# A change to a kernel

A Trainium2 kernel in Tile for eight cores. Each change is traced through the code before it is run; then its result is given, and at the end why.

## The inputs

From the reference program:

~~~python
D_MODEL = 2048
BATCH = 1
SEQ = 512
DEPTH = 1
CHUNK = 64
LEFT_CHUNKS = 8
BAND = LEFT_CHUNKS + 1
MIX_WIDTH = D_MODEL
ATTN_WIDTH = MIX_WIDTH // 2
POOL_WIDTH = MIX_WIDTH - ATTN_WIDTH
HEAD_DIM = 128
N_HEADS = ATTN_WIDTH // HEAD_DIM
REL_CLIP = 128
POOL_WINDOWS = (2, 4, 8, 16)
N_POOL_GROUPS = len(POOL_WINDOWS)
POOL_GROUP = POOL_WIDTH // N_POOL_GROUPS
IN_WIDTH = 3 * ATTN_WIDTH + POOL_WIDTH
D_FF = 5632
CONV_WIDTH = 3
NORM_EPS = 1e-6
kernel_name = "hybrid_chunked_attn_multiscale_pool_convffn"
_drawn_inputs = setup_float32
def setup_float32(seed: int = 0) -> dict:
    key = jax.random.key(0)
    ks = jax.random.split(key, 16)
    f32 = jnp.float32
    nrm = lambda k, shape, s: jax.random.normal(k, shape, f32) * s
    gain = lambda k, n: 1.0 + 0.02 * jax.random.normal(k, (DEPTH, n), f32)
    return {
        "x": nrm(ks[0], (BATCH, SEQ, D_MODEL), 1.0),
        "pre_mix_g": gain(ks[1], D_MODEL),
        "w_in": nrm(ks[2], (DEPTH, D_MODEL, IN_WIDTH), D_MODEL ** -0.5),
        "rel_bias": nrm(ks[3], (DEPTH, N_HEADS, 2 * REL_CLIP + 1), 0.1),
        "pool_w": nrm(ks[4], (DEPTH, N_POOL_GROUPS, POOL_GROUP, POOL_GROUP), POOL_GROUP ** -0.5),
        "pool_scale": gain(ks[5], POOL_WIDTH),
        "w_o": nrm(ks[6], (DEPTH, MIX_WIDTH, D_MODEL), MIX_WIDTH ** -0.5),
        "post_mix_g": gain(ks[7], D_MODEL),
        "pre_ffn_g": gain(ks[8], D_MODEL),
        "w_up": nrm(ks[9], (DEPTH, D_MODEL, 2 * D_FF), D_MODEL ** -0.5),
        "conv_w": nrm(ks[10], (DEPTH, CONV_WIDTH, 2 * D_FF), CONV_WIDTH ** -0.5),
        "conv_b": nrm(ks[11], (DEPTH, 2 * D_FF), 0.01),
        "w_down": nrm(ks[12], (DEPTH, D_FF, D_MODEL), D_FF ** -0.5),
        "post_ffn_g": gain(ks[13], D_MODEL),
    }
def setup_float32(seed=0):
    import zlib
    import numpy as np
    out = dict(_drawn_inputs(seed))
    spreads = {}
    factors = {'pre_mix_g': 3.249,
     'rel_bias': 5.425,
     'pool_scale': 3.342,
     'post_mix_g': 3.428,
     'pre_ffn_g': 3.434,
     'conv_b': 6.831,
     'post_ffn_g': 4.813}
    for name, (base, spread) in spreads.items():
        noise = np.random.default_rng([zlib.crc32(name.encode()), seed]).standard_normal(out[name].shape)
        drawn = base * np.exp(spread * noise) if base else spread * noise
        out[name] = __import__('jax').numpy.asarray(drawn.astype(out[name].dtype))
    for name, factor in factors.items():
        out[name] = (out[name] * factor).astype(out[name].dtype)
    return out
def setup_inputs():
    return {k: jnp.asarray(v).astype(jnp.bfloat16) for k, v in setup_float32(0).items()}
~~~

## The kernel

This version passes the check below.

~~~python
import concourse.bass as bass
from concourse import mybir
from concourse.masks import make_identity
AF = mybir.ActivationFunctionType
OP = mybir.AluOpType
BF = mybir.dt.bfloat16
F32 = mybir.dt.float32
I32 = mybir.dt.int32
AX = mybir.AxisListType.X
GROUPS = [list(range(8))]
NT = 4
T = 128
D = 2048
FF = 5632
FC = 704
EPS = 1e-6
def input_shard_spec():
    c8 = ("core_a", "core_b", "hbm")
    return {
        "rel_bias": (None, c8, None),
        "w_o": (None, None, c8),
        "w_down": (None, None, c8),
        "post_mix_g": (None, c8),
        "pre_ffn_g": (None, c8),
        "post_ffn_g": (None, c8),
    }
def kernel(tc, ins, outs):
    nc = tc.nc
    out = outs[0]
    x = ins["x"]
    from contextlib import ExitStack
    with ExitStack() as es:
        cst = es.enter_context(tc.sbuf_pool(name="cst", bufs=1))
        wk = es.enter_context(tc.sbuf_pool(name="wk", bufs=2))
        dram = es.enter_context(tc.tile_pool(name="dram", bufs=1, space=bass.MemoryType.DRAM))
        pp = es.enter_context(tc.psum_pool(name="pp", bufs=1))
        def ps(tag, bufs, dt=F32, n=512):
            return pp.tile([128, n], dt, name=tag, tag=tag, bufs=bufs)
        from concourse.mybir import EngineType as ET
        es.enter_context(tc.manual_schedule(engines={ET.PE, ET.Activation, ET.DVE, ET.Pool, ET.SP}))
        xq = cst.tile([128, 4, 2, 128], BF, name="xq")
        xqT = cst.tile([128, 4, 2, T], BF, name="xqT")
        xall = [cst.tile([128, 8, 2, T], BF, name=f"xall{c}", tag=f"xall{c}") for c in range(4)]
        ssq = cst.tile([128, 1], F32, name="ssq")
        ssall = cst.tile([128, 8, 1], F32, name="ssall")
        dss4 = cst.tile([128, NT], F32, name="dss4")
        rstd4 = cst.tile([128, NT], F32, name="rstd4")
        gate = cst.tile([1, 4], BF, name="gate")
        win = [cst.tile([128, 8, 4, 128], BF, name=f"win{h}", tag=f"win{h}") for h in range(2)]
        xoa = cst.tile([128, NT, 256], BF, name="xoa")
        xo = [xoa[:, t, :] for t in range(NT)]
        wo = cst.tile([128, 16, 256], BF, name="wo")
        wop = cst.tile([128, 8, 256], BF, name="wop", tag="wop")
        pwr = cst.tile([128, 8, 256], BF, name="pwr", tag="pwr")
        pwt = cst.tile([128, 8, 256], BF, name="pwt", tag="pwt")
        wupa = cst.tile([128, 16, 2, 256], BF, name="wupa")
        wupb = cst.tile([128, 16, 2, 448], BF, name="wupb")
        wdn = cst.tile([128, 44, 256], BF, name="wdn")
        ga_r = cst.tile([8, 128], BF, name="ga_r")
        gb_r = cst.tile([10, 128], BF, name="gb_r")
        cr = cst.tile([8, FC], BF, name="cr")
        g1b = cst.tile([128, 256], BF, name="g1b")
        g3b = cst.tile([128, 256], BF, name="g3b")
        bx = cst.tile([1, 512], BF, name="bx")
        hk = cst.tile([128, 256], BF, name="hk")
        bxd = dram.tile([1, 512], BF, name="bxd")
        dss = [dss4[:, t:t + 1] for t in range(NT)]
        zs = [cst.tile([128, 512], BF, name=f"z{t}") for t in range(NT)]
        qTs = [cst.tile([128, T], BF, name=f"qT{t}") for t in range(NT)]
        kT = cst.tile([128, NT * T], BF, name="kT")
        apT = [cst.tile([128, 2, T], BF, name=f"apT{t}") for t in range(NT)]
        apall = [cst.tile([128, 8, 2, T], BF, name=f"apall{t}", tag=f"x{t}") for t in range(NT)]
        wuph = cst.tile([128, 16, 2, 64], BF, name="wuph", tag="xall0")
        st = [cst.tile([128, 3], F32, name=f"st{t}") for t in range(NT)]
        stall = [cst.tile([128, 9, 3], F32, name=f"stall{t}") for t in range(NT)]
        mgs = [cst.tile([128, 256], F32, name=f"mg{t}") for t in range(NT)]
        h2s = [cst.tile([128, 2, T + 2], BF, name=f"h2s{t}") for t in range(NT)]
        h2all = [cst.tile([128, 8, 2, T + 2], BF, name=f"h2all{t}", tag="xall2" if t == 2 else f"h2all{t}") for t in range(NT)]
        lag_i = cst.tile([128, 2, 128], I32, name="lag_i", tag="x2_0")
        pos_i = cst.tile([128, 128], I32, name="pos_i", tag="x2_1")
        x2 = [cst.tile([128, 256], F32, name=f"x2_{t}", tag=f"x2_{t}") for t in range(NT)]
        acts = [cst.tile([128, 5, T], BF, name=f"acts{t}") for t in range(NT)]
        acth = [cst.tile([64, T], BF, name=f"acth{t}") for t in range(NT)]
        acta = [cst.tile([128, 8, 2, T], BF, name=f"acta{t}", tag=("pwr", "pwt", "wop", "xall3")[t]) for t in range(NT)]
        actb = [cst.tile([128, 8, 3, T], BF, name=f"actb{t}", tag=f"win{t % 2}") for t in range(NT)]
        acthall = [cst.tile([128, 8, T], BF, name=f"acthall{t}", tag=f"acthall{t % 2}") for t in range(NT)]
        s2 = [cst.tile([128, 1], F32, name=f"s2_{t}") for t in range(NT)]
        s2all = [cst.tile([128, 9, 1], F32, name=f"s2all{t}") for t in range(NT)]
        osl = [cst.tile([128, 256], BF, name=f"osl{t}") for t in range(NT)]
        oall = [cst.tile([128, 8, 256], BF, name=f"oall{t}", tag=f"x{t}") for t in range(NT)]
        ident = cst.tile([128, 128], BF, name="ident")
        anti = cst.tile([128, 128], BF, name="anti")
        ones = cst.tile([1, 128], BF, name="ones")
        m1 = cst.tile([1, 128], BF, name="m1")
        m2 = cst.tile([1, 128], BF, name="m2")
        mhalf = cst.tile([128, NT], F32, name="mhalf")
        band = cst.tile([128, 3, 128], BF, name="band")
        gaT = cst.tile([128, 8], F32, name="gaT")
        gbT = cst.tile([128, 10], F32, name="gbT")
        prT = cst.tile([128, 40], F32, name="prT")
        prH = cst.tile([128, 4], F32, name="prH")
        rstds = [rstd4[:, t:t + 1] for t in range(NT)]
        warm = cst.tile([1, 8], F32, name="warm")
        pwsrc = ins["pool_w"][0].rearrange("g (h p) d -> p (g h) d", p=128)
        for b in range(2):
            nc.scalar.dma_start(out=pwr[:, b * 4:b * 4 + 4, :], in_=pwsrc[:, b * 4:b * 4 + 4, :])
        pid = nc.sync.partition_id()
        nc.sync.dma_start(out=xq[:], in_=x[0, :, :].rearrange("t (c h e p) -> t c h (e p)", c=4, h=2, e=2)[
            bass.ds((pid // 2) * T, T), :, bass.ds(pid % 2, 1), :].rearrange("t c h (e p) -> t c (h e) p", e=2))
        nc.sync.dma_start(out=ga_r[:], in_=ins["pre_mix_g"][0, :].rearrange("(c h e p) -> h c e p", c=4, h=2, e=2)[
            bass.ds(pid % 2, 1), :, :, :].rearrange("h c e p -> (h c) e p"))
        wsrc = ins["w_in"][0, :, :].rearrange("(k p) (s c) -> p k s c", p=128, s=4)
        for k0, k1 in ((0, 4), (4, 8), (8, 12), (12, 14), (14, 16)):
            for s in range(4):
                nc.sync.dma_start(out=win[k0 // 8][:, k0 % 8:k0 % 8 + k1 - k0, s, :],
                                  in_=wsrc[:, k0:k1, s, bass.ds(pid * 128, 128)])
            if k0 == 0:
                nc.sync.dma_start(out=gb_r[0:2, :], in_=ins["pre_ffn_g"][0, :].rearrange("(k p) -> k p", p=128))
                nc.sync.dma_start(out=gb_r[2:10, :], in_=ins["pool_scale"][0, :].rearrange("(k p) -> k p", p=128))
                nc.sync.dma_start(out=cr[0:6, :], in_=ins["conv_w"][0].rearrange("t (v c) -> (t v) c", v=2)[:, bass.ds(pid * FC, FC)])
                nc.sync.dma_start(out=cr[6:8, :], in_=ins["conv_b"][0].rearrange("(v c) -> v c", v=2)[:, bass.ds(pid * FC, FC)])
        wosrc = ins["w_o"][0].rearrange("(k p) c -> p k c", p=128)
        for k0 in (8, 12, 0, 4):
            nc.sync.dma_start(out=wo[:, k0:k0 + 4, :], in_=wosrc[:, k0:k0 + 4, :])
        nc.sync.dma_start(out=xoa[:], in_=x[0, :, :].rearrange("(t p) c -> p t c", p=T)[:, :, bass.ds(pid * 256, 256)])
        nc.sync.dma_start(out=g1b[:], in_=ins["post_mix_g"][0:1, :].broadcast_to([128, 256]))
        late = []
        def load(out, in_, depth=3):
            d = nc.sync.dma_start(out=out, in_=in_)
            if len(late) >= depth:
                tc.add_manual_dep(d.ins, late[-depth].ins.name,
                                  mybir.DependencyInfo(mybir.DependencyClass.Sync, mybir.DependencyReason.DATA),
                                  reason="keep the DMA queue short")
            late.append(d)
        usrc = ins["w_up"][0].rearrange("(k p) (v c) -> p k v c", p=128, v=2)
        def load_wupa(i):
            k0, v = i // 2 * 4, i % 2
            load(wupa[:, k0:k0 + 4, v, :], usrc[:, k0:k0 + 4, v, bass.ds(pid * FC, 256)], min(max(len(late), 1), 3))
        for i in range(5):
            load_wupa(i)
        def load_wup():
            late.clear()
            late.append(R["ap0"])
            for i in range(5, 8):
                load_wupa(i)
            for k0 in range(0, 16, 2):
                for v in range(2):
                    load(wupb[:, k0:k0 + 2, v, :], usrc[:, k0:k0 + 2, v, bass.ds(pid * FC + 256, 448)])
        wds = ins["w_down"][0]
        wdr = wds.rearrange("(r f) c -> r f c", r=8)
        def load_wdn():
            load(g3b[:], ins["post_ffn_g"][0:1, :].broadcast_to([128, 256]))
            for r in range(8):
                load(wdn[:, r * 5:(r + 1) * 5, :], wdr[r, 0:640, :].rearrange("(j p) c -> p j c", p=128))
            for h in range(2):
                load(wdn[h * 64:(h + 1) * 64, 40:44, :],
                     wds.rearrange("(q h f) c -> h f q c", q=4, h=2)[h, 640:704, :, :])
        make_identity(nc, ident[:])
        nc.scalar.dma_start(out=bx[0:1, 0:257], in_=ins["rel_bias"][0, :, :])
        nc.vector.memset(warm[:], 0.0)
        nc.scalar.activation(out=warm[:, 0:1], in_=warm[:, 1:2], func=AF.Exp)
        def toeplitz():
            nc.gpsimd.memset(anti[:], 0.0)
            nc.gpsimd.affine_select(out=anti[:], in_=anti[:], compare_op=OP.not_equal, fill=1.0, base=-127,
                                    pattern=[[1, 128]], channel_multiplier=1)
            nc.gpsimd.tensor_copy(out=bx[0:1, 257:512], in_=bx[0:1, 256:257].broadcast_to([1, 255]))
            nc.gpsimd.iota(lag_i[:], pattern=[[128, 2], [1, 128]], base=0, channel_multiplier=-1)
            nc.gpsimd.iota(pos_i[:], pattern=[[1, 128]], base=1, channel_multiplier=0)
        def hankel():
            nc.scalar.dma_start(out=bxd[:], in_=bx[:])
            bxa = bxd[:]
            nc.scalar.dma_start(out=hk[:], in_=bass.AP(bxa.tensor, bxa.offset + 1, [[1, 128], [1, 256]]))
        nc.vector.memset(mhalf[:], -0.5)
        nc.vector.memset(ones[:], 1.0)
        nc.vector.memset(m1[:], 0.0)
        nc.vector.memset(m1[:, 0:64], 1.0)
        nc.vector.memset(m2[:], 0.0)
        nc.vector.memset(m2[:, 64:128], -1e30)
        nc.vector.memset(h2s[0][:, :, 0:2], 0.0)
        wtab = wk.tile([128, 4], F32, name="wtab", bufs=1)
        for g, w in enumerate((2, 4, 8, 16)):
            nc.vector.memset(wtab[:, g:g + 1], float(w))
        for t in range(NT):
            nc.vector.memset(stall[t][:, 8, :], 0.0)
            nc.vector.memset(stall[t][:, 8, 0:1], EPS)
            nc.vector.memset(s2all[t][:, 8, :], EPS)
        pid_v = nc.vector.partition_id()
        def bands():
            wv = wk.tile([128, 1], F32, name="wv", bufs=1)
            wr = wk.tile([128, 1], F32, name="wr", bufs=1)
            lag = mgs[0][:].rearrange("p (b f) -> p b f", b=2)
            msk = mgs[1][:].rearrange("p (b f) -> p b f", b=2)
            pos = mgs[2][:, 0:128]
            nc.vector.tensor_copy(out=wv[:], in_=wtab[:, bass.ds(pid_v // 2, 1)])
            nc.vector.reciprocal(out=wr[:], in_=wv[:])
            nc.vector.tensor_copy(out=lag, in_=lag_i[:])
            nc.vector.tensor_copy(out=pos, in_=pos_i[:])
            nc.vector.tensor_scalar(out=msk, in0=lag, scalar1=wv[:], scalar2=None, op0=OP.is_lt)
            nc.vector.scalar_tensor_tensor(out=msk, in0=lag, scalar=0.0, in1=msk, op0=OP.is_ge, op1=OP.mult)
            nc.vector.tensor_scalar(out=pos, in0=pos, scalar1=wv[:], scalar2=None, op0=OP.min)
            nc.vector.reciprocal(out=pos, in_=pos)
            nc.vector.tensor_tensor(out=pos, in0=pos, in1=msk[:, 0, :], op=OP.mult)
            nc.vector.tensor_tensor(out=band[:, 0, :], in0=pos, in1=ident[:], op=OP.subtract)
            nc.vector.scalar_tensor_tensor(out=band[:, 1, :], in0=msk[:, 0, :], scalar=wr[:], in1=ident[:],
                                           op0=OP.mult, op1=OP.subtract)
            nc.vector.tensor_scalar(out=band[:, 2, :], in0=msk[:, 1, :], scalar1=wr[:], scalar2=None, op0=OP.mult)
        def rsqrt(y, v):
            nc.gpsimd.tensor_tensor(out=y, in0=v, in1=mhalf[:, 0:y.shape[-1]], op=OP.pow)
        class Sends:
            def __init__(self, stream, outs_):
                self.es = ExitStack()
                self.cc = self.es.enter_context(tc.collective(replica_groups=GROUPS, sems=len(outs_), stream=stream,
                                                              shared_outs=[d for o in outs_ for d in o]))
                self.free = list(self.cc.sems)
            def send(self, *pairs):
                sem = self.free.pop(0)
                tot = 0
                for d, s, p in pairs:
                    tot += self.cc.remote_dma_broadcast_einops(d, s, remote_sem=sem, repeat=p)
                self.cc.wait_inc(sem, tot, acquire=[d for d, _, _ in pairs])
            def close(self):
                assert not self.free
                self.es.close()
        ops = []
        rings = {"tr": 2, "big": 4, "acc": 2, "cv": 4, "gel": 2}
        def op(eng, dur, fn, need=(), make=(), take=None, free=(), lat=0.0, fifo=None):
            ops.append(dict(eng=eng, dur=dur, fn=fn, need=list(need), make=list(make), take=take, free=list(free), lat=lat,
                            fifo=fifo))
        patience = {"PE": 0.4}
        def plan(known):
            done = {k: (v, None) for k, v in known.items()}
            free_at = {"PE": 22.0, "DVE": 15.0}
            taken = {r: [] for r in rings}
            taken["big"] = [("z", t) for t in range(4)]
            freed = {}
            holders = {}
            for o in ops:
                for f in o["free"]:
                    holders[f] = holders.get(f, 0) + 1
            left = list(range(len(ops)))
            order = []
            while left:
                first = {}
                queues = set()
                for n in left:
                    o = ops[n]
                    if o["fifo"] in queues:
                        continue
                    if o["fifo"]:
                        queues.add(o["fifo"])
                    e = o["eng"]
                    t0 = free_at.get(e, 0.0)
                    ok = True
                    for k in o["need"]:
                        if k not in done:
                            ok = False
                            break
                        tk, ek = done[k]
                        t0 = max(t0, tk + (0.0 if ek is None else 0.1 if ek == e else 0.2))
                    if not ok:
                        continue
                    if o["take"]:
                        q = taken[o["take"][0]]
                        d = rings[o["take"][0]]
                        if len(q) >= d:
                            if q[-d] not in freed:
                                continue
                            t0 = max(t0, freed[q[-d]] + 0.2)
                    if e not in first or t0 < first[e][0] - patience.get(e, 0.15):
                        first[e] = (t0, n)
                best = min(first.values()) if first else None
                assert best is not None, [ops[n]["need"] for n in left[:4]]
                t0, n = best
                o = ops[n]
                free_at[o["eng"]] = t0 + o["dur"]
                if o["take"]:
                    taken[o["take"][0]].append(o["take"][1])
                for f in o["free"]:
                    holders[f] -= 1
                    if not holders[f]:
                        freed[f] = t0 + o["dur"]
                for k in o["make"]:
                    done[k] = (t0 + o["dur"] + o["lat"], o["eng"])
                left.remove(n)
                order.append((t0, n))
            return [ops[n] for _, n in order]
        R = {}
        def open_block(name, outs_, need):
            def f():
                R[name] = Sends(name, outs_)
            op("Pool", 0.7, f, need, [name])
        def net(block, key, data, need, pairs):
            op("Pool", 0.15, lambda: R[block].send(*pairs), list(need) + [block], [(key, "sent")], lat=0.5)
            op("DMA", data, None, [(key, "sent")], [key], lat=0.25)
        def net_loads(name, n, dur, gate, depth=3):
            for i in range(n):
                op("DMA", dur, None, [gate if i < depth else (name, i - depth)], [(name, i)] + ([name] if i == n - 1 else []),
                   lat=1.7)
        junka = cst.tile([128, 256], BF, name="junka")
        junkb = cst.tile([128, 256], BF, name="junkb")
        prs = [cst.tile([128, (t + 1) * T], BF, name=f"pr{t}") for t in range(NT)]
        pTs = [cst.tile([128, (t + 1) * T], BF, name=f"pT{t}") for t in range(NT)]
        def small(name, n=1):
            return [cst.tile([128, n], F32, name=f"{name}{t}") for t in range(NT)]
        nmx, ssum, sm, r1, qq, v2, r2, sm2, r3 = (small("nmx"), small("ssum"), small("sm", 3), small("r1"), small("qq"),
                                                  small("v2"), small("r2"), small("sm2"), small("r3"))
        h2 = [cst.tile([128, 256], BF, name=f"h2_{t}") for t in range(2)]
        def sumsq():
            nc.scalar.activation(out=wdn[:, 0:4, :].rearrange("p k c -> p (k c)"),
                                 in_=xq[:].rearrange("p c e f -> p (c e f)"), func=AF.Square, scale=float(D) ** -0.5,
                                 accum_out=ssq[:])
        def x_pe(hh):
            tp = R["tx", hh] = ps("tr", 2, BF, 1024)
            for i in range(4):
                nc.tensor.transpose(tp[:, i * 128:(i + 1) * 128], xq[:, hh * 2 + i // 2, i % 2, :], ident[:])
        def x_ev(hh):
            nc.vector.tensor_tensor(out=xqT[:, hh * 2:hh * 2 + 2, :, :].rearrange("p c e f -> p (c e) f"),
                                    in0=R["tx", hh][:, 0:512].rearrange("p (k f) -> p k f", k=4),
                                    in1=gaT[:, hh * 4:(hh + 1) * 4].unsqueeze(2).broadcast_to([128, 4, 128]),
                                    op=OP.mult)
        def x_send(c):
            R["a"].send((xall[c][:], xqT[:, c, :, :], "R p e f -> S p R e f"))
        def x_stats():
            nc.vector.tensor_reduce(out=dss4[:], in_=ssall[:].rearrange("p (t h) s -> p t (h s)", h=2), axis=AX, op=OP.add)
            nc.vector.tensor_scalar(out=dss4[:], in0=dss4[:], scalar1=EPS, scalar2=None, op0=OP.add)
        def zmm(t, ks):
            if ks[0] == 0:
                R["z", t] = ps("big", 4)
            zp = R["z", t]
            for k in ks:
                c, h, e = k // 4, (k // 2) % 2, k % 2
                nc.tensor.matmul(zp[:], lhsT=xall[c][:, 2 * t + h, e, :],
                                 rhs=win[k // 8][:, k % 8, :, :].rearrange("p s c -> p (s c)"),
                                 start=(k == 0), stop=(k == 15))
        def zevac(t):
            nc.scalar.activation(out=zs[t][:], in_=R["z", t][:], func=AF.Copy, scale=rstds[t])
        def qk_pe(t):
            tq = R["qk", t] = ps("tr", 2, BF, 1024)
            nc.tensor.transpose(tq[:, 0:128], zs[t][:, 0:128], ident[:])
            nc.tensor.transpose(tq[:, 128:256], zs[t][:, 128:256], ident[:])
        def qk_ev(t):
            tq = R["qk", t]
            nc.vector.tensor_scalar(out=qTs[t][:], in0=tq[:, 0:128], scalar1=128.0 ** -0.5, scalar2=None, op0=OP.mult)
            nc.vector.tensor_copy(out=kT[:, t * T:(t + 1) * T], in_=tq[:, 128:256])
        def scores(t):
            n = (t + 1) * T
            sp = R["sp", t] = ps("big", 4)
            nc.tensor.matmul(sp[:, 0:n], lhsT=qTs[t][:], rhs=kT[:, 0:n], start=True, stop=False)
            if t >= 1:
                nc.tensor.matmul(sp[:, (t - 1) * T:t * T], lhsT=hk[:, 128:256], rhs=anti[:], start=False, stop=False)
            if t >= 2:
                nc.tensor.matmul(sp[:, 0:(t - 1) * T], lhsT=ones[:], rhs=bx[0:1, 256:256 + (t - 1) * T],
                                 start=False, stop=False)
            nc.tensor.matmul(sp[:, t * T:n], lhsT=m1[:], rhs=m2[:], start=False, stop=False)
            nc.tensor.matmul(sp[:, t * T:n], lhsT=hk[:, 0:128], rhs=anti[:], start=False, stop=True)
        def rowmax(t):
            nc.vector.reduce_max(out=nmx[t][:], in_=R["sp", t][:, 0:(t + 1) * T], axis=AX, negate=True)
        def expo(t):
            nc.scalar.activation(out=prs[t][:], in_=R["sp", t][:, 0:(t + 1) * T], func=AF.Exp, bias=nmx[t][:],
                                 accum_out=ssum[t][:])
        def normp(t):
            nc.vector.reciprocal(out=ssum[t][:], in_=ssum[t][:])
            nc.vector.tensor_scalar(out=prs[t][:], in0=prs[t][:], scalar1=ssum[t][:], scalar2=None, op0=OP.mult)
        def pt_pe(t):
            tp = R["pt", t] = ps("tr", 2, BF, 1024)
            for j in range(t + 1):
                nc.tensor.transpose(tp[:, j * T:(j + 1) * T], prs[t][:, j * T:(j + 1) * T], ident[:])
        def pt_ev(t):
            nc.vector.tensor_copy(out=pTs[t][:], in_=R["pt", t][:, 0:(t + 1) * T])
        def pv(t):
            o = R["pv", t] = ps("acc", 2)
            for j in range(t + 1):
                nc.tensor.matmul(o[:, 0:128], lhsT=zs[j][:, 256:384], rhs=pTs[t][:, j * T:(j + 1) * T],
                                 start=(j == 0), stop=(j == t))
        def pv_ev(t):
            R[f"ap{t}"] = nc.scalar.copy(out=apT[t][:, 0, :], in_=R["pv", t][:, 0:128])
        def pool_pe(t):
            o = R["pl", t] = ps("acc", 2)
            nc.tensor.matmul(o[:, 0:T], lhsT=zs[t][:, 384:512], rhs=band[:, 0 if t == 0 else 1, :], start=True,
                             stop=(t == 0))
            if t:
                nc.tensor.matmul(o[:, 0:T], lhsT=zs[t - 1][:, 384:512], rhs=band[:, 2, :], start=False, stop=True)
        def pool_ev(t):
            nc.scalar.copy(out=apT[t][:, 1, :], in_=R["pl", t][:, 0:T])
        def params_pe():
            tp = R["par"] = ps("tr", 2, BF, 1024)
            for j in range(5):
                nc.tensor.transpose(tp[:, j * 8:(j + 1) * 8], cr[:, j * 128:(j + 1) * 128], ident[0:8, 0:8])
            nc.tensor.transpose(tp[0:64, 40:48], cr[:, 640:704], ident[0:8, 0:8])
            nc.tensor.transpose(tp[:, 48:58], gb_r[:], ident[0:10, 0:10])
        def params_ev():
            tp = R["par"]
            nc.vector.tensor_copy(out=gbT[:], in_=tp[:, 48:58])
            nc.vector.tensor_copy(out=prT[:], in_=tp[:, 0:40])
            hv = tp[0:64, 40:48].rearrange("p (i v) -> p i v", v=2)
            for v in range(2):
                nc.vector.tensor_copy(out=prH[v * 64:(v + 1) * 64, :], in_=hv[:, :, v])
        def pwt_pe(i):
            tp = R["pw", i] = ps("acc", 2, BF, 1024)
            for q in range(4):
                b = i * 4 + q
                for h in range(2):
                    nc.tensor.transpose(tp[:, q * 256 + h * 128:q * 256 + (h + 1) * 128],
                                        pwr[:, (b // 2) * 2 + h, (b % 2) * 128:(b % 2 + 1) * 128], ident[:])
        def pwt_ev(i, qs):
            for q in qs:
                b = i * 4 + q
                nc.scalar.activation(out=pwt[:, b, :], in_=R["pw", i][:, q * 256:(q + 1) * 256], func=AF.Copy,
                                     scale=gbT[:, 2 + b:3 + b])
        def wop_pe(g):
            o = R["wop", g] = ps("big", 4)
            for h in range(2):
                for dh in range(2):
                    nc.tensor.matmul(o[:, h * 256:(h + 1) * 256], lhsT=pwt[:, g * 2 + dh, h * 128:(h + 1) * 128],
                                     rhs=wo[:, 8 + g * 2 + dh, :], start=(dh == 0), stop=(dh == 1))
        def wop_ev(g):
            nc.vector.tensor_copy(out=wop[:, g * 2:g * 2 + 2, :], in_=R["wop", g][:].rearrange("p (h c) -> p h c", h=2))
        def mix(t, i):
            if i == 0:
                R["mix", t] = ps("acc", 2)
            mp = R["mix", t]
            for r in range(4 * i, 4 * i + 4):
                nc.tensor.matmul(mp[:, 0:256], lhsT=apall[t][:, r, 0, :], rhs=wo[:, r, :], start=(r == 0), stop=False)
                nc.tensor.matmul(mp[:, 0:256], lhsT=apall[t][:, r, 1, :], rhs=wop[:, r, :], start=False, stop=(r == 7))
        def m_sq(t):
            nc.scalar.activation(out=junka[:], in_=R["mix", t][:, 0:256], func=AF.Square, scale=float(D) ** -0.5,
                                 accum_out=st[t][:, 0:1])
        def m_g(t):
            nc.vector.tensor_tensor(out=mgs[t][:], in0=R["mix", t][:, 0:256], in1=g1b[:], op=OP.mult)
        def m_x(t):
            nc.vector.scalar_tensor_tensor(out=junkb[:], in0=mgs[t][:], scalar=2.0 / D, in1=xo[t], op0=OP.mult,
                                           op1=OP.mult, accum_out=st[t][:, 1:2])
        def m_gsq(t):
            nc.scalar.activation(out=junka[:], in_=mgs[t][:], func=AF.Square, scale=float(D) ** -0.5,
                                 accum_out=st[t][:, 2:3])
        def stsum(t):
            nc.vector.tensor_reduce(out=sm[t][:], in_=stall[t][:].rearrange("p r s -> p s r"), axis=AX, op=OP.add)
        def norm_a(t):
            nc.vector.reciprocal(out=qq[t][:], in_=sm[t][:, 0:1])
            nc.vector.tensor_scalar(out=qq[t][:], in0=sm[t][:, 2:3], scalar1=qq[t][:], scalar2=dss[t], op0=OP.mult,
                                    op1=OP.add)
        def norm_b(t):
            nc.gpsimd.tensor_scalar(out=v2[t][:], in0=sm[t][:, 1:2], scalar1=r1[t][:], scalar2=qq[t][:], op0=OP.mult,
                                    op1=OP.add)
            rsqrt(r2[t][:], v2[t][:])
        def resid(t):
            nc.vector.scalar_tensor_tensor(out=x2[t][:], in0=mgs[t][:], scalar=r1[t][:], in1=xo[t], op0=OP.mult,
                                           op1=OP.add)
        def h2calc(t):
            nc.scalar.activation(out=h2[t % 2][:], in_=x2[t][:], func=AF.Copy, scale=r2[t][:])
        def h2_pe(t):
            tp = R["h2", t] = ps("tr", 2, BF, 1024)
            for j in range(2):
                nc.tensor.transpose(tp[:, j * 128:(j + 1) * 128], h2[t % 2][:, j * 128:(j + 1) * 128], ident[:])
        def h2_ev0(t):
            nc.scalar.activation(out=h2s[t][:, 0, 2:T + 2], in_=R["h2", t][:, 0:128], func=AF.Copy, scale=gbT[:, 0:1])
        def h2_ev1(t):
            nc.vector.tensor_scalar(out=h2s[t][:, 1, 2:T + 2], in0=R["h2", t][:, 128:256], scalar1=gbT[:, 1:2],
                                    scalar2=None, op0=OP.mult)
            if t:
                nc.vector.tensor_copy(out=h2s[t][:, :, 0:2], in_=h2s[t - 1][:, :, T:T + 2])
        def up_mm(t, j, v):
            u = R["u", t, j, v] = ps("big", 4)
            hv = h2all[t][:].rearrange("p r j f -> p (r j) f")
            for k in range(16):
                if j == 5:
                    w = wuph[:, k, :, :].rearrange("p v c -> p (v c)")
                elif j < 2:
                    w = wupa[:, k, v, j * 128:(j + 1) * 128]
                else:
                    w = wupb[:, k, v, (j - 2) * 128:(j - 1) * 128]
                nc.tensor.matmul(u[:, 0:T + 2], lhsT=w, rhs=hv[:, k, :], start=(k == 0), stop=(k == 15))
        def pcol(j, v, i):
            return prH[:, i:i + 1] if j == 5 else prT[:, j * 8 + i * 2 + v:j * 8 + i * 2 + v + 1]
        def conv_a(t, j, v):
            c = R["c", t, j, v] = wk.tile([128, T], F32, name="cv", bufs=4)
            nc.scalar.activation(out=c[:], in_=R["u", t, j, v][:, 2:T + 2], func=AF.Identity, scale=pcol(j, v, 2),
                                 bias=pcol(j, v, 3))
        def conv_v(t, j, v):
            c, u = R["c", t, j, v], R["u", t, j, v]
            for i in (1, 0):
                nc.vector.scalar_tensor_tensor(out=c[:], in0=u[:, i:T + i], scalar=pcol(j, v, i), in1=c[:], op0=OP.mult,
                                               op1=OP.add)
        def gelu(t, j):
            n = 64 if j == 5 else 128
            g = R["g", t, j] = wk.tile([128, T], F32, name="gel", bufs=2)
            nc.scalar.activation(out=g[0:n, :], in_=R["c", t, j, 0][0:n, :], func=AF.Gelu_apprx_tanh)
            if j == 5:
                vv = R["vv", t] = wk.tile([64, T], F32, name="vvh", bufs=2)
                nc.scalar.copy(out=vv[:], in_=R["c", t, 5, 0][64:128, :])
        def glu(t, j):
            g = R["g", t, j]
            if j == 5:
                nc.vector.tensor_tensor(out=acth[t][:], in0=g[0:64, :], in1=R["vv", t][:], op=OP.mult)
            else:
                nc.vector.tensor_tensor(out=acts[t][:, j, :], in0=g[:], in1=R["c", t, j, 1][:], op=OP.mult)
        def act_outs(t):
            return [[actb[t][:], acthall[t][0:64, :, :]]]
        def o_outs(t):
            return [[s2all[t][:, 0:8, :]], [oall[t][:]]]
        def merge_half(t):
            nc.vector.tensor_copy(out=acthall[t][64:128, 0::2, :], in_=acthall[t][0:64, 1::2, :])
        def down_a(t):
            yp = R["y", t] = ps("acc", 2)
            for r in range(8):
                for j in range(2):
                    nc.tensor.matmul(yp[:, 0:256], lhsT=acta[t][:, r, j, :], rhs=wdn[:, r * 5 + j, :],
                                     start=(r == 0 and j == 0), stop=False)
        def down_b(t):
            yp = R["y", t]
            for r in range(8):
                for j in range(2, 5):
                    nc.tensor.matmul(yp[:, 0:256], lhsT=actb[t][:, r, j - 2, :], rhs=wdn[:, r * 5 + j, :], start=False,
                                     stop=False)
            for q in range(4):
                nc.tensor.matmul(yp[:, 0:256], lhsT=acthall[t][:, 2 * q, :], rhs=wdn[:, 40 + q, :], start=False,
                                 stop=(q == 3))
        def y_sq(t):
            R["ysq", t] = nc.scalar.activation(out=junka[:], in_=R["y", t][:, 0:256], func=AF.Square,
                                               scale=float(D) ** -0.5, accum_out=s2[t][:])
        def y_g(t):
            nc.vector.tensor_tensor(out=mgs[t][:], in0=R["y", t][:, 0:256], in1=g3b[:], op=OP.mult)
        def y_sum(t):
            nc.vector.tensor_reduce(out=sm2[t][:], in_=s2all[t][:].rearrange("p r s -> p s r"), axis=AX, op=OP.add)
        def y_out(t):
            nc.vector.scalar_tensor_tensor(out=osl[t][:], in0=mgs[t][:], scalar=r3[t][:], in1=x2[t][:], op0=OP.mult,
                                           op1=OP.add)
        def store(t):
            d = nc.sync.dma_start(out=out[0, t * T:(t + 1) * T, :], in_=oall[t][:].rearrange("p r f -> p (r f)"))
            if t == 2:
                tc.add_manual_dep(d.ins, R["ysq", 3].ins.name,
                                  mybir.DependencyInfo(mybir.DependencyClass.Sync, mybir.DependencyReason.DATA),
                                  reason="let the last statistics pass first")
        def store_half(t, h):
            (nc.scalar if h else nc.sync).dma_start(out=out[0, t * T + h * 64:t * T + (h + 1) * 64, :],
                                                    in_=oall[t][h * 64:(h + 1) * 64, :, :].rearrange("p r f -> p (r f)"))
        R["a"] = Sends("a", [[xall[0][:]], [xall[1][:]], [ssall[:]], [xall[2][:]], [xall[3][:]]]
                       + [[apall[t][:]] for t in range(NT)] + [[stall[t][:, 0:8, :]] for t in range(NT)]
                       + [[h2all[t][:]] for t in range(2)])
        wp = ps("acc", 2)
        def keep_warm(n):
            for _ in range(n):
                nc.tensor.matmul(wp[:, 0:128], lhsT=ident[:], rhs=ident[:], start=True, stop=True)
        keep_warm(28)
        tp = ps("tr", 2, BF, 1024)
        nc.tensor.transpose(tp[:, 0:8], ga_r[:], ident[0:8, 0:8])
        nc.vector.tensor_copy(out=gaT[:], in_=tp[:, 0:8])
        sumsq()
        for hh in range(2):
            x_pe(hh)
            x_ev(hh)
        keep_warm(40)
        toeplitz()
        x_send(0)
        x_send(1)
        R["a"].send((ssall[:], ssq[:], "R p s -> S p R s"))
        hankel()
        nc.gpsimd.tensor_copy(out=gate[:, 0:1], in_=win[0][0:1, 4, 0, 0:1])
        x_send(2)
        x_stats()
        rsqrt(rstd4[:], dss4[:])
        nc.gpsimd.tensor_copy(out=gate[:, 1:2], in_=win[1][0:1, 0, 0, 0:1])
        x_send(3)
        bands()
        for k0, k1 in ((0, 4), (4, 8), (8, 12)):
            for t in range(NT):
                zmm(t, range(k0, k1))
        def close_block(name, need, make):
            op("Pool", 0.0, lambda: R[name].close(), need, [make])
        def attention(t):
            n = t + 1
            op("Activation", 0.58, lambda: zevac(t), [("z", t)], [("zs", t)], free=[("z", t)])
            op("PE", 0.14, lambda: pool_pe(t), [("zs", i) for i in range(max(t - 1, 0), n)], [("pl", t)],
               take=("acc", ("pl", t)))
            op("Activation", 0.17, lambda: pool_ev(t), [("pl", t)], [("app", t)], free=[("pl", t)])
            op("PE", 0.14, lambda: qk_pe(t), [("zs", t)], [("tq", t)], take=("tr", ("tq", t)))
            op("DVE", 0.27, lambda: qk_ev(t), [("tq", t)], [("qk", t)], free=[("tq", t)])
            op("PE", 0.2 + 0.1 * n, lambda: scores(t), [("qk", i) for i in range(n)], [("sp", t)],
               take=("big", ("sp", t)))
            op("DVE", 0.08 + 0.13 * n, lambda: rowmax(t), [("sp", t)], [("nmx", t)])
            op("Activation", 0.24 + 0.11 * n, lambda: expo(t), [("nmx", t)], [("pr", t)], free=[("sp", t)])
            op("DVE", 0.34 + 0.04 * n, lambda: normp(t), [("pr", t)], [("prn", t)])
            op("PE", 0.07 * n, lambda: pt_pe(t), [("prn", t)], [("tpt", t)], take=("tr", ("tpt", t)))
            op("DVE", 0.07 + 0.067 * n, lambda: pt_ev(t), [("tpt", t)], [("pT", t)], free=[("tpt", t)])
            op("PE", 0.07 * n, lambda: pv(t), [("pT", t)], [("pv", t)], take=("acc", ("pv", t)))
            op("Activation", 0.17, lambda: pv_ev(t), [("pv", t)], [("ap", t)], free=[("pv", t)])
        def wop_prep():
            op("PE", 0.2, params_pe, ["cr"], ["tpar"], take=("tr", "tpar"))
            op("DVE", 0.35, params_ev, ["tpar"], ["par"], free=["tpar"])
            for i in range(2):
                op("PE", 0.53, lambda i=i: pwt_pe(i), ["pw"], [("tpw", i)], take=("acc", ("tpw", i)))
                for q in range(4):
                    op("Activation", 0.37, lambda i=i, q=q: pwt_ev(i, (q,)), [("tpw", i), "par"], [("pwt", i, q)],
                       free=[("tpw", i)] if q == 3 else ())
            for g in range(4):
                op("PE", 0.54, lambda g=g: wop_pe(g), ["wop", ("pwt", g // 2, 2 * (g % 2)), ("pwt", g // 2, 2 * (g % 2) + 1)],
                   [("wp", g)], take=("big", ("wp", g)))
                op("DVE", 0.61, lambda g=g: wop_ev(g), [("wp", g)], [("wope", g)], free=[("wp", g)])
        def mixer(t):
            op("PE", 1.06, lambda: mix(t, 0), [("apall", t), "wo"] + [("wope", g) for g in range(2)], [("mix0", t)],
               take=("acc", ("mix", t)))
            op("PE", 1.06, lambda: mix(t, 1), [("mix0", t)] + [("wope", g) for g in range(2, 4)], [("mix", t)])
            op("DVE", 0.36, lambda: m_g(t), [("mix", t)], [("mg", t)], free=[("mix", t)])
            op("Activation", 0.36, lambda: m_sq(t), [("mix", t)], [("sa", t)], free=[("mix", t)])
            op("DVE", 0.4, lambda: m_x(t), [("mg", t)], [("sb", t)])
            op("Activation", 0.41, lambda: m_gsq(t), [("mg", t)], [("sc", t)])
            net("a", ("st", t), 0.05, [("sa", t), ("sb", t), ("sc", t)],
                [(stall[t][:, 0:8, :], st[t][:], "R p s -> S p R s")])
            op("DVE", 0.12, lambda: stsum(t), [("st", t)], [("sm", t)])
            op("Pool", 0.51, lambda: rsqrt(r1[t][:], sm[t][:, 0:1]), [("sm", t)], [("r1", t)])
            op("DVE", 0.45, lambda: norm_a(t), [("sm", t)], [("qq", t)])
            op("Pool", 1.0, lambda: norm_b(t), [("r1", t), ("qq", t)], [("r2", t)])
            op("DVE", 0.42, lambda: resid(t), [("r1", t)], [("x2", t)])
            op("Activation", 0.32, lambda: h2calc(t), [("x2", t), ("r2", t)] + ([("h2_", t - 2)] if t >= 2 else []), [("h2", t)])
            op("PE", 0.14, lambda: h2_pe(t), [("h2", t)], [("h2_", t)], take=("tr", ("h2_", t)))
            op("Activation", 0.26, lambda: h2_ev0(t), [("h2_", t)], [("h2a", t)], free=[("h2_", t)])
            op("DVE", 0.3, lambda: h2_ev1(t), [("h2_", t)] + ([("h2a", t - 1), ("h2b", t - 1)] if t else []),
               [("h2b", t)], free=[("h2_", t)])
            net("a" if t < 2 else "b", ("h2all", t), 1.48, [("h2a", t), ("h2b", t)], [(h2all[t][:], h2s[t][:], "R p j f -> S p R j f")])
        def send_ap(t):
            net("a", ("apall", t), 1.46, [("ap", t), ("app", t)], [(apall[t][:], apT[t][:], "R p j f -> S p R j f")])
        def up(t, js):
            for j in js:
                w = "wupa" if j < 2 else "wuph" if j == 5 else "wupb"
                vs = (0,) if j == 5 else (0, 1)
                for v in vs:
                    op("PE", 1.09, lambda j=j, v=v: up_mm(t, j, v), [("h2all", t), w], [("u", t, j, v)],
                       take=("big", ("u", t, j, v)), fifo="up")
                    op("Activation", 0.34, lambda j=j, v=v: conv_a(t, j, v), [("u", t, j, v)], [("ca", t, j, v)],
                       take=("cv", ("c", t, j, v)), fifo="cv")
                    op("DVE", 0.55, lambda j=j, v=v: conv_v(t, j, v), [("ca", t, j, v)], [("c", t, j, v)],
                       free=[("u", t, j, v)])
                op("Activation", 0.5 if j == 5 else 0.3, lambda j=j: gelu(t, j), [("c", t, j, v) for v in vs] + ["gelu"],
                   [("g", t, j)], take=("gel", ("g", t, j)), fifo="gel", free=[("c", t, j, 0)])
                op("DVE", 0.27, lambda j=j: glu(t, j), [("g", t, j)], [("act", t, j)],
                   free=[("g", t, j)] + ([("c", t, j, 1)] if j < 5 else []))
        def send_a(B, t):
            net(B, ("acta", t), 1.5, [("act", t, 0), ("act", t, 1)], [(acta[t][:], acts[t][:, 0:2, :], "R p j f -> S p R j f")])
        def send_b(B, t):
            net(B, ("actb", t), 2.6, [("act", t, j) for j in range(2, 6)],
                [(actb[t][:], acts[t][:, 2:5, :], "R p j f -> S p R j f"),
                 (acthall[t][0:64, :, :], acth[t][:], "R p f -> S p R f")])
            op("DVE", 0.35, lambda: merge_half(t), [("actb", t)], [("acth", t)])
        def down(B, t):
            op("PE", 2.11, lambda: down_a(t), [("acta", t), "wdn"], [("ya", t)], take=("acc", ("y", t)))
            op("PE", 3.7, lambda: down_b(t), [("ya", t), ("actb", t), ("acth", t)], [("y", t)])
            op("Activation", 0.36, lambda: y_sq(t), [("y", t)], [("s2", t)], free=[("y", t)])
            op("DVE", 0.4, lambda: y_g(t), [("y", t)], [("yg", t)], free=[("y", t)])
            net(B, ("s2all", t), 0.05, [("s2", t)], [(s2all[t][:, 0:8, :], s2[t][:], "R p s -> S p R s")])
        def finish(B, t):
            op("DVE", 0.12, lambda: y_sum(t), [("s2all", t)], [("sm2", t)])
            op("Pool", 0.51, lambda: rsqrt(r3[t][:], sm2[t][:]), [("sm2", t)], [("r3", t)])
            op("DVE", 0.4, lambda: y_out(t), [("r3", t), ("yg", t)], [("o", t)])
            if t < 3:
                net(B, ("oall", t), 1.46, [("o", t)], [(oall[t][:], osl[t][:], "R p f -> S p R f")])
                op("SP", 0.5, lambda: store(t), [("oall", t)] + ([("s2", 3)] if t == 2 else []), [("done", t)])
            else:
                for h in range(2):
                    net(B, ("oall", t, h), 0.73, [("o", t)], [(oall[t][h * 64:(h + 1) * 64, :, :],
                                                              osl[t][h * 64:(h + 1) * 64, :], "R p f -> S p R f")])
                    op("Activation" if h else "SP", 0.5, lambda h=h: store_half(t, h), [("oall", t, h)], [("done", t, h)])
        for t in range(NT):
            op("PE", 1.06, lambda t=t: zmm(t, range(12, 16)), ["w15"], [("z", t)])
        for t in range(3):
            attention(t)
            send_ap(t)
            if t == 0:
                wop_prep()
        mixer(0)
        attention(3)
        send_ap(3)
        mixer(1)
        mixer(2)
        op("Activation", 1.4, lambda: nc.scalar.activation(out=warm[:, 0:1], in_=warm[:, 1:2], func=AF.Gelu_apprx_tanh),
           [("pr", 3)], ["gelu"])
        op("SP", 0.1, load_wup, [("ap", 0)], ["wupl"])
        op("SP", 0.1, load_wdn, ["wupl"], ["wdnl"])
        net_loads("wupa", 3, 0.78, "wupl")
        net_loads("wupb", 16, 0.69, "wupa")
        net_loads("wdn", 11, 0.98, "wupb")
        mixer(3)
        close_block("a", [("apall", t) for t in range(NT)]
                    + [("st", t) for t in range(NT)] + [("h2all", t) for t in range(2)], "a.")
        open_block("b", [[h2all[2][:]], [h2all[3][:]]], ["a."] + [("z", t) for t in range(NT)])
        up(0, (0, 1))
        for t in (1, 2):
            up(t, (0, 1))
        close_block("b", [("h2all", 2), ("h2all", 3)], "b.")
        open_block("c", [[acta[t][:]] for t in range(NT)] + act_outs(0) + act_outs(1) + o_outs(0),
                   ["b.", ("mix", 3)] + [("z", t) for t in range(NT)])
        for t in range(3):
            send_a("c", t)
        up(0, (2, 3, 4))
        op("DVE", 0.62, lambda: nc.vector.tensor_copy(out=wuph[:], in_=wupb[:, :, :, 384:448]), ["wupb", ("z", 3)], ["wuph"])
        up(0, (5,))
        send_b("c", 0)
        up(3, (0, 1))
        send_a("c", 3)
        up(1, (2, 3, 4, 5))
        send_b("c", 1)
        down("c", 0)
        finish("c", 0)
        up(2, (2, 3, 4, 5))
        close_block("c", [("oall", 0), ("actb", 1), ("acta", 3)], "c.")
        open_block("d", act_outs(2) + o_outs(1), ["c.", ("y", 0)])
        send_b("d", 2)
        down("d", 1)
        finish("d", 1)
        up(3, (2, 3, 4, 5))
        close_block("d", [("oall", 1), ("actb", 2)], "d.")
        open_block("e", act_outs(3) + o_outs(2) + o_outs(3) + [[]], ["d.", ("y", 1), ("mix", 3)])
        send_b("e", 3)
        down("e", 2)
        finish("e", 2)
        down("e", 3)
        finish("e", 3)
        close_block("e", [("oall", 2), ("oall", 3, 0), ("oall", 3, 1)], "e.")
        known = {"a": 5.0, "w15": 22.0, "cr": 11.0, "pw": 5.0, "wop": 24.9, "wo": 26.5}
        for o in plan(known):
            if o["fn"]:
                o["fn"]()
~~~

## The check

Each version is built for the chip and then run in the instruction-level simulator with its race detector on. The run must end, and the outputs must be finite and agree with the reference within bounds. A version can fail by a data race, a semaphore race, a deadlock, NaN or inf, wrong values, a read of memory that it has not written, or a refusal by the build. The simulator fills memory that was never written with NaN and refuses most reads of bytes that still belong to an earlier tile. Tile gives a tile its slot at its first write; tiles of one tag take their slots in the order in which the code first writes them, while other ready work may be reordered; a deadlock over slots is found when the kernel is built.

## Change 1, to the kernel above

~~~diff
--- before.py
+++ after.py
@@ -14,6 +14,28 @@
 FF = 5632
 FC = 704
 EPS = 1e-6
+ORDER = (
+    19, 0, 20, 1, 4, 7, 5, 39, 3, 8, 6, 9, 88, 2, 10, 11, 21, 12, 54, 13, 42, 22, 26, 14, 43, 25, 28, 15, 91, 57,
+    16, 44, 24, 58, 17, 142, 30, 143, 144, 45, 23, 33, 92, 29, 89, 59, 18, 34, 90, 46, 37, 60, 27, 31, 47, 61, 146,
+    38, 48, 40, 35, 49, 41, 145, 32, 50, 55, 93, 51, 36, 56, 52, 69, 94, 147, 62, 95, 53, 63, 70, 141, 64, 96, 148,
+    65, 71, 97, 72, 73, 149, 74, 103, 98, 66, 150, 75, 67, 99, 76, 104, 68, 100, 77, 101, 79, 78, 106, 105, 80, 102,
+    81, 108, 122, 107, 82, 109, 152, 83, 123, 84, 85, 110, 153, 86, 111, 174, 113, 151, 125, 112, 124, 87, 114, 126,
+    127, 175, 115, 128, 116, 155, 177, 176, 117, 195, 118, 119, 129, 154, 179, 178, 120, 130, 156, 132, 198, 131,
+    196, 121, 180, 133, 134, 203, 197, 199, 200, 135, 158, 204, 136, 206, 157, 137, 138, 201, 205, 181, 159, 202,
+    211, 207, 193, 182, 194, 184, 161, 208, 214, 139, 212, 183, 160, 209, 213, 185, 219, 140, 186, 215, 210, 216,
+    187, 222, 220, 162, 217, 221, 188, 227, 190, 189, 223, 218, 191, 224, 230, 228, 192, 225, 229, 235, 231, 226,
+    275, 165, 232, 238, 236, 243, 244, 164, 237, 233, 251, 245, 247, 234, 239, 163, 240, 254, 252, 168, 241, 253,
+    259, 255, 242, 167, 249, 256, 262, 260, 166, 257, 261, 267, 171, 263, 258, 264, 270, 170, 268, 265, 269, 169,
+    276, 271, 266, 272, 250, 284, 277, 273, 278, 287, 285, 274, 173, 279, 286, 292, 172, 288, 280, 281, 289, 295,
+    246, 293, 290, 294, 302, 296, 291, 282, 297, 334, 303, 298, 304, 299, 300, 248, 305, 283, 310, 306, 301, 307,
+    313, 311, 308, 312, 318, 309, 314, 315, 380, 319, 316, 320, 317, 335, 321, 336, 337, 338, 326, 322, 339, 323,
+    346, 340, 327, 341, 324, 328, 349, 325, 347, 342, 329, 348, 343, 354, 350, 330, 351, 331, 344, 357, 355, 352,
+    356, 362, 332, 353, 358, 345, 359, 365, 363, 360, 364, 370, 366, 361, 367, 375, 376, 392, 333, 371, 368, 372,
+    395, 393, 369, 373, 394, 381, 374, 396, 377, 397, 398, 378, 399, 400, 383, 382, 384, 379, 403, 401, 385, 402,
+    408, 386, 404, 387, 405, 411, 388, 409, 406, 410, 389, 416, 412, 407, 390, 413, 426, 417, 414, 418, 415, 391,
+    421, 422, 419, 420, 427, 423, 424, 438, 428, 429, 425, 430, 431, 432, 439, 433, 434, 435, 436, 441, 440, 442,
+    437, 443, 444, 445, 446, 447, 450, 448, 451, 449, 452, 453,
+)
 def input_shard_spec():
     c8 = ("core_a", "core_b", "hbm")
     return {
@@ -222,68 +244,8 @@
                 assert not self.free
                 self.es.close()
         ops = []
-        rings = {"tr": 2, "big": 4, "acc": 2, "cv": 4, "gel": 2}
         def op(eng, dur, fn, need=(), make=(), take=None, free=(), lat=0.0, fifo=None):
-            ops.append(dict(eng=eng, dur=dur, fn=fn, need=list(need), make=list(make), take=take, free=list(free), lat=lat,
-                            fifo=fifo))
-        patience = {"PE": 0.4}
-        def plan(known):
-            done = {k: (v, None) for k, v in known.items()}
-            free_at = {"PE": 22.0, "DVE": 15.0}
-            taken = {r: [] for r in rings}
-            taken["big"] = [("z", t) for t in range(4)]
-            freed = {}
-            holders = {}
-            for o in ops:
-                for f in o["free"]:
-                    holders[f] = holders.get(f, 0) + 1
-            left = list(range(len(ops)))
-            order = []
-            while left:
-                first = {}
-                queues = set()
-                for n in left:
-                    o = ops[n]
-                    if o["fifo"] in queues:
-                        continue
-                    if o["fifo"]:
-                        queues.add(o["fifo"])
-                    e = o["eng"]
-                    t0 = free_at.get(e, 0.0)
-                    ok = True
-                    for k in o["need"]:
-                        if k not in done:
-                            ok = False
-                            break
-                        tk, ek = done[k]
-                        t0 = max(t0, tk + (0.0 if ek is None else 0.1 if ek == e else 0.2))
-                    if not ok:
-                        continue
-                    if o["take"]:
-                        q = taken[o["take"][0]]
-                        d = rings[o["take"][0]]
-                        if len(q) >= d:
-                            if q[-d] not in freed:
-                                continue
-                            t0 = max(t0, freed[q[-d]] + 0.2)
-                    if e not in first or t0 < first[e][0] - patience.get(e, 0.15):
-                        first[e] = (t0, n)
-                best = min(first.values()) if first else None
-                assert best is not None, [ops[n]["need"] for n in left[:4]]
-                t0, n = best
-                o = ops[n]
-                free_at[o["eng"]] = t0 + o["dur"]
-                if o["take"]:
-                    taken[o["take"][0]].append(o["take"][1])
-                for f in o["free"]:
-                    holders[f] -= 1
-                    if not holders[f]:
-                        freed[f] = t0 + o["dur"]
-                for k in o["make"]:
-                    done[k] = (t0 + o["dur"] + o["lat"], o["eng"])
-                left.remove(n)
-                order.append((t0, n))
-            return [ops[n] for _, n in order]
+            ops.append(fn)
         R = {}
         def open_block(name, outs_, need):
             def f():
@@ -715,7 +677,6 @@
         down("e", 3)
         finish("e", 3)
         close_block("e", [("oall", 2), ("oall", 3, 0), ("oall", 3, 1)], "e.")
-        known = {"a": 5.0, "w15": 22.0, "cr": 11.0, "pw": 5.0, "wop": 24.9, "wo": 26.5}
-        for o in plan(known):
-            if o["fn"]:
-                o["fn"]()
+        for n in ORDER:
+            if ops[n]:
+                ops[n]()
~~~

### Trace

1. The diff, hunk by hunk.
 - Hunk 1 adds `ORDER`, a fixed tuple of op numbers, as Python data only.
 - Hunk 2 removes `rings`, `patience` and `plan`, and `op` now appends only `fn`. The fields `need`, `make`, `take`, `free` and `fifo` are dropped, and with them the ring-depth test for tags "tr" (2), "big" (4), "acc" (2), "cv" (4) and "gel" (2).
 - Hunk 3 replaces the loop over `plan(known)` by `for n in ORDER: if ops[n]: ops[n]()`.
 - No shape, bank, semaphore or operand changes. Only the issue order on each engine changes.

2. Numbering. The `zmm` tail ops are 0 to 3. `attention(0)` appends 13 ops, 4 to 16: zevac 4, pool_pe 5, pool_ev 6, qk_pe 7, qk_ev 8, scores 9, rowmax 10, expo 11, normp 12, pt_pe 13, pt_ev 14, pv 15, pv_ev 16. `send_ap(0)` is 17 and 18.
 - `wop_prep`: params_pe 19, params_ev 20, pwt_pe(0) 21, pwt_ev(0, q=0..3) 22 to 25, pwt_pe(1) 26, pwt_ev(1, q=0..3) 27 to 30, then wop_pe/wop_ev pairs 31 to 38.
 - `attention(1)` is 39 to 51, its send 52 and 53. `attention(2)` is 54 to 66, its send 67 and 68. `mixer(0)` is 69 to 87, `attention(3)` 88 to 100.
 - Op 141 is the Gelu warm, 142 `load_wup`, 143 `load_wdn`. The load placeholders run 144 to 173, `mixer(3)` 174 to 192, close "a" 193, open "b" 194.
 - The tail reaches 453 for close "e". The tuple's largest number is 453, so the count agrees.

3. Could a call fail in Python? `R["ap0"]` is set by op 16, and 142 (`load_wup`) stands after 16. `store(2)` is 437 and reads `R["ysq", 3]`, set by 440, which stands before it. The `None` DMA placeholders are skipped by `if ops[n]`. The lambdas bind loop variables through defaults. Nothing fails here.

4. Are data needs kept at the start? The head is 19, 0, 20, 1, 4, 7, 5, 39, 3, 8, 6, 9, 88, 2, 10, 11, 21, 12, 54, 13, 42, 22, 26, 14, 43, 25, 28, 15, 91, 57, 16, 44, 24, 58, 17, 142, 30, 143, 144, 45, 23. Op 39 (zevac1) follows 1, 88 (zevac3) follows 3, and 54 (zevac2) follows 2. Op 22 reads `gbT`, written by 20. Wop_pe(0), op 31, comes after 22 and 23; wop_pe(1), op 33, after 24 and 25. These producers precede their readers.

5. Tag "big", four slots. z0 to z3 hold all four from the earlier `zmm` calls. Op 9 (`sp0`) is the fifth taker, and z0's last reader, op 4, stands before it. Wop_pe(1) and scores(1) come later, after z1, z3 and z2 are read by 39, 88 and 54. The head does not block here.

6. Tag "tr", two slots. The takers are params 19, qk0 7, pt0 13, qk1 42. Op 13 needs params' slot, read by 20. Op 42 needs tq0, read by 8. Op 91 (qk_pe3) needs tpt0, read by 14, and 57 (qk_pe2) needs tq1, read by 43. All those readers stand earlier, so this ring is clear at the head.

7. Tag "acc", two slots. The takers in order are `wp` (keep_warm), pl0 (op 5), tpw0 (op 21), tpw1 (op 26), pv0 (op 15).
 - `wp` has no reader, so it is free after the keep_warm matmuls. pl0 is read by 6. So 21 and 26 fill both slots.
 - `pwt_ev` reads `R["pw", i][:, q * 256:(q + 1) * 256]`: tpw0 is read by 22, 23, 24, 25 and tpw1 by 27, 28, 29, 30.

8. The question is whether either slot is free when op 15 makes its first write, `nc.tensor.matmul(o[:, 0:128], ...)` with `o = R["pv", t] = ps("acc", 2)`.
 - Before 15 the tuple holds only 22 and 25 of tpw0's readers, and only 28 of tpw1's.
 - Readers 24 and 23 of tpw0 come after 15, as do 27, 29 and 30 of tpw1. Neither tile has seen all its accessors, so both slots are occupied.
 - The removed op record put the "free" mark on q = 3 alone (`free=[("tpw", i)] if q == 3 else ()`). That stood for the whole tile only while q = 3 ran last. Here 25 precedes 24 and 23.

9. Does the wait resolve later? Op 15 on PE waits for the end of tpw0 (23 and 24 outstanding) or of tpw1 (27, 29, 30 outstanding).
 - All these readers are `nc.scalar.activation`, on the Activation engine.
 - In the tuple, Activation gets 25, 28, 16, 24, 30, 23 in that order over this stretch. Op 16 is `nc.scalar.copy(out=apT[t][:, 0, :], in_=R["pv", t][:, 0:128])`, and it reads the tile that op 15 writes.
 - `tc.manual_schedule(engines={ET.PE, ET.Activation, ...})` keeps Activation in written order, and the Trainium skill's TensorE page states ScalarE's queue is strict FIFO. So 24 and 23 cannot pass 16.

10. The chain closes. Op 15 waits for a slot, the slot waits for 23 and 24, those wait behind 16 on Activation, and 16 waits for op 15's result. The other slot gives the same loop, since 30, 29 and 27 also stand behind 16. No timing breaks it: it needs only program order and the two slots of "acc". A PSUM bank race is not possible in its place, because Tile withholds the slot rather than sharing it.

11. Other places, briefly. Op 89 (pool_pe3) precedes 27 while tpw1 is still unread there, and 90, its evacuation on Activation, also precedes 27. If slots rotate, that would be a second loop; if any free slot serves, pv0's is usable after 16. The collectives keep order: 193 before 194, and 243 before 244. The Gelu warm 141 follows 95 (expo3). None of these is met before op 15.

12. Weighing. The fault at op 15 is certain on every schedule and comes first, while the builder assigns slots. No number is produced before it, so wrong values, NaN or a race cannot precede it. The forecast is a slot deadlock over tag "acc", found when the kernel is built.

Verdict before the run: it deadlocks (chance of passing: 5 in 100).

### Result

The version deadlocked.

~~~text
concourse.bass_interp.DeadlockException: Deadlock detected!
Tile acc_605 (needed by I-606, InstMatmult from kernel.py::335) is waiting for a slot of tag 'acc' (without tag= or offset=, a tile's tag is its name) of pool 'pp' (bufs=2); all of that tag's slots are held by acc_573, acc_591.
If the tiles on a line above must be live at the same time, raise bufs= for their tag or give some of them another tag.
Core 0, ins I-608, InstMatmult from kernel.py::301 deadlocked waiting for instruction I-606, InstMatmult from kernel.py::335 to start in instruction I-608
Core 0, ins I-609, InstMatmult from kernel.py::302 deadlocked waiting for instruction I-608, InstMatmult from kernel.py::301 to start in instruction I-609
Core 0, ins I-611, InstMatmult from kernel.py::301 deadlocked waiting for instruction I-608, InstMatmult from kernel.py::301 to start in instruction I-611
Core 0, ins I-611, InstMatmult from kernel.py::301 deadlocked waiting for instruction I-609, InstMatmult from kernel.py::302 to start in instruction I-611
Core 0, ins I-612, InstMatmult from kernel.py::302 deadlocked waiting for instruction I-608, InstMatmult from kernel.py::301 to start in instruction I-612
Core 0, ins I-613, InstTensorCopy from kernel.py::338 deadlocked waiting for instruction I-606, InstMatmult from kernel.py::335 to complete in instruction I-613
Core 0, ins I-615, InstMatmult from kernel.py::310 deadlocked waiting for instruction I-612, InstMatmult from kernel.py::302 to start in instruction I-615
Core 0, ins I-616, InstMatmult from kernel.py::312 deadlocked waiting for instruction I-615, InstMatmult from kernel.py::310 to start in instruction I-616
Core 0, ins I-617, InstMatmult from kernel.py::316 deadlocked waiting for instruction I-616, InstMatmult from kernels/tile
~~~

## Trying a fix

Step 8 found it: I-606 at line 335 is op 15's first `pv` matmul, `acc_605` its tile, `acc_573` and `acc_591` the two `pwt_pe` tiles. Ops 23 and 24 must precede 15; 27 must precede 89, which step 11 named.

~~~diff
--- before.py
+++ after.py
@@ -16,6 +16,6 @@
 EPS = 1e-6
 ORDER = (
-    19, 0, 20, 1, 4, 7, 5, 39, 3, 8, 6, 9, 88, 2, 10, 11, 21, 12, 54, 13, 42, 22, 26, 14, 43, 25, 28, 15, 91, 57,
-    16, 44, 24, 58, 17, 142, 30, 143, 144, 45, 23, 33, 92, 29, 89, 59, 18, 34, 90, 46, 37, 60, 27, 31, 47, 61, 146,
+    19, 0, 20, 1, 4, 7, 5, 39, 3, 8, 6, 9, 88, 2, 10, 11, 21, 12, 54, 13, 42, 22, 26, 14, 43, 25, 24, 23, 28, 15, 91, 57,
+    16, 44, 58, 17, 142, 30, 143, 144, 45, 33, 92, 29, 27, 89, 59, 18, 34, 90, 46, 37, 60, 31, 47, 61, 146,
     38, 48, 40, 35, 49, 41, 145, 32, 50, 55, 93, 51, 36, 56, 52, 69, 94, 147, 62, 95, 53, 63, 70, 141, 64, 96, 148,
     65, 71, 97, 72, 73, 149, 74, 103, 98, 66, 150, 75, 67, 99, 76, 104, 68, 100, 77, 101, 79, 78, 106, 105, 80, 102,
~~~

All four reads of the first `pwt_pe` tile now precede op 15, and all four of the second precede op 89, so each taker finds a slot. The tuple stays a permutation. Recounting the later takers of "acc", "tr", "big", "cv" and "gel" finds no overfull tag, and every send falls between its block's open and close. What remains is a race or hidden wait that the new order exposes across cores. Chance of passing: 90 in 100.

The patched version passed the check.

The run confirms that the edited order passes the check; the patched version was not run on a chip. It cures the fault and keeps the fixed tuple. It gives up the old place of ops 23 and 24 behind `pv_ev(0)` on Activation, and that of op 27 behind 89. "Ops 23 and 24 must precede 15" is too strong: it is enough that they precede op 16 on Activation, and the readers of the other tile, 27, 29 and 30, would serve as well there. No run kept 27 behind 89 with the rest of the patch, so "27 must precede 89" is not shown: if any free slot serves, the slot of `pv0`, last read by op 16 before 89, is enough. The inert mark `if q == 3` still misstates the release.

## Why change 1 failed

The case turns on one rule of Tile: a slot passes on only after every accessor of its tile, and under `tc.manual_schedule` no accessor on Activation can pass an earlier instruction there. The passing kernel marked the tile free at q = 3 alone, but its planner took the four equal-need `pwt_ev` ops by lowest number, so q = 3 came last. `ORDER` lost that protection.

On a chip. The build stops while the instructions are being ordered, so no program exists and nothing reaches a chip.

The trace in hindsight. The forecast was right, and by the real cause. Steps 8 and 9 decided it, and the recounted op numbers 0 to 453 agree.

Step 11 is false in "while tpw1 is still unread there": 28, 30 and 29 stand before 89, so only 27 is outstanding.

Step 11's second loop, over 89 and 27, was left open and no result settles it. The patched version puts 27 before 89, so it lacks that loop under either way of choosing a slot.

To carry over. When a planner is replaced by a fixed issue order, list for each ring tag every accessor of each tile, and check that, for at least one tile holding a slot, every accessor stands before the next taker and before its first dependent, direct or indirect, on that accessor's in-order engine. A free mark on one of several readers holds only while that reader runs last.
